# A change to a kernel

A Trainium2 kernel in raw Bass. Each change is traced through the code before it is run; then its result is given, and at the end why.

## The inputs

From the reference program:

~~~python
D_MODEL = 2048
BATCH = 1
SEQ = 256
DEPTH = 2
DEC_BATCH = 8
DEC_SEQ = 4
PAST_LEN = 2048
PAGE_SIZE = 128
MIX_WIDTH = D_MODEL
SWA_WIDTH = MIX_WIDTH // 2
RET_WIDTH = MIX_WIDTH - SWA_WIDTH
SWA_HEADS = 8
SWA_KV_HEADS = 2
SWA_HEAD_DIM = SWA_WIDTH // SWA_HEADS
WINDOW = 128
BLOCK = WINDOW
RET_HEADS = 4
RET_KEY_DIM = RET_WIDTH // RET_HEADS
RET_VAL_DIM = RET_WIDTH // RET_HEADS
RET_CHUNK = 128
ROPE_BASE = 10000.0
N_BUCKETS = 32
MAX_DISTANCE = 128
EPS = 1e-6
_FF_RAW = -(-8 * D_MODEL // 3)
D_FF = -(-_FF_RAW // 256) * 256
_SEG = (SWA_HEADS * SWA_HEAD_DIM, SWA_KV_HEADS * SWA_HEAD_DIM, SWA_KV_HEADS * SWA_HEAD_DIM,
        RET_HEADS * RET_KEY_DIM, RET_HEADS * RET_KEY_DIM, RET_HEADS * RET_VAL_DIM, RET_WIDTH)
IN_COLS = sum(_SEG)
SPLITS = tuple(int(s) for s in np.cumsum(_SEG)[:-1])
kernel_name = "hymba_swa_sink_retention_decode_step"
_drawn_inputs = setup_inputs
def setup_inputs(seed: int = 0) -> dict:
    key = jax.random.key(seed)
    ks = jax.random.split(key, 16)
    f32 = jnp.float32
    kv_shape = (DEPTH, DEC_BATCH, WINDOW, SWA_KV_HEADS, SWA_HEAD_DIM)
    return {
        "x_prompt": jax.random.normal(ks[0], (BATCH, SEQ, D_MODEL), f32),
        "x_sample": jax.random.normal(ks[1], (DEC_BATCH, DEC_SEQ, D_MODEL), f32),
        "cache_k_win": jax.random.normal(ks[2], kv_shape, f32),
        "cache_v_win": jax.random.normal(ks[3], kv_shape, f32),
        "state_ret": 0.5 * jax.random.normal(ks[4], (DEPTH, DEC_BATCH, RET_HEADS, RET_KEY_DIM, RET_VAL_DIM), f32),
        "rel_bias": 0.5 * jax.random.normal(ks[5], (N_BUCKETS, SWA_HEADS), f32),
        "w_in": jax.random.normal(ks[6], (DEPTH, D_MODEL, IN_COLS), f32) * D_MODEL ** -0.5,
        "sinks": 0.5 * jax.random.normal(ks[7], (DEPTH, SWA_HEADS), f32),
        "w_o": jax.random.normal(ks[8], (DEPTH, MIX_WIDTH, D_MODEL), f32) * MIX_WIDTH ** -0.5,
        "norm_mix": 1.0 + 0.05 * jax.random.normal(ks[9], (DEPTH, D_MODEL), f32),
        "norm_ffn": 1.0 + 0.05 * jax.random.normal(ks[10], (DEPTH, D_MODEL), f32),
        "w_gate_up": jax.random.normal(ks[11], (DEPTH, D_MODEL, 2 * D_FF), f32) * D_MODEL ** -0.5,
        "w_down": jax.random.normal(ks[12], (DEPTH, D_FF, D_MODEL), f32) * D_FF ** -0.5,
        "norm_final": 1.0 + 0.05 * jax.random.normal(ks[13], (D_MODEL,), f32),
    }
def setup_inputs(seed=0):
    import zlib
    import numpy as np
    out = dict(_drawn_inputs(seed))
    spreads = {}
    factors = {'sinks': 6.715}
    for name, (base, spread) in spreads.items():
        noise = np.random.default_rng([zlib.crc32(name.encode()), seed]).standard_normal(out[name].shape)
        drawn = base * np.exp(spread * noise) if base else spread * noise
        out[name] = __import__('jax').numpy.asarray(drawn.astype(out[name].dtype))
    for name, factor in factors.items():
        out[name] = (out[name] * factor).astype(out[name].dtype)
    return out
~~~

## The kernel

This version passes the check below. Parts that the changes do not touch are left out, as marked.

~~~python
from contextlib import ExitStack
import concourse.bass as bass
from concourse import mybir
F32 = mybir.dt.float32
F32R = mybir.dt.float32r
ACT = mybir.ActivationFunctionType
ALU = mybir.AluOpType
AX = mybir.AxisListType
P = 128
D_MODEL = 2048
DEPTH = 2
NP = 256
# ... lines 13 to 15 left out
T = NP + NS
KT = D_MODEL // P
D_FF = 5632
FT = D_FF // P
HEADS = 8
KV = 2
WIN = 128
RH = 4
# ... lines 24 to 28 left out
R_IN, R_O, R_FFN, R_DOWN = 0, 22, 30, 74
ROUNDS = 98
P_IN, P_O, P_FFN, P_DOWN = 0, 22, 30, 74
PAIRS_PER_ACC = 41
FULL = (4, 4, 4, 4)
DOWN_ROUNDS = (FULL, FULL, (4, 4, 2, 2))
CREDIT = 2
LEAD = 3
XLEN = 3 * P
# ... lines 38 to 44 left out
TABLE_COLS = _at
# ... lines 46 to 57 left out
def use_number(name, layer, group=0):
# ... lines 59 to 62 left out
    at = layer * (pre + RH * grp + post) + names.index(name)
    if part == "group":
        return at + group * grp + pre
    if part == "post":
        return at + pre + RH * grp
    return at
def hybrid_trunk(nc, xT, cache_k, cache_v, state, rel_bias, w_in, sinks, sinksT, w_o, gainsT, w_gate_up,
                 w_down, tables, onehot, yT, new_kp, new_vp, new_rp, new_ks, new_vs, new_rs):
    bias_rows = nc.dram_tensor("bias_rows", (HEADS, P, XLEN), F32)
    with ExitStack() as ctx:
        def sb(name, shape, dt=F32):
            return ctx.enter_context(nc.sbuf_tensor(name, shape, dt))
        def sem(name):
            return ctx.enter_context(nc.semaphore(name))
        x_res = sb("x_res", [P, KT, T])
        xg_hi = sb("xg_hi", [P, KT, T], F32R)
        xg_lo = sb("xg_lo", [P, KT, T], F32R)
# ... lines 80 to 82 left out
        cst = sb("cst", [P, TABLE_COLS])
        gains = sb("gains", [P, 2 * DEPTH + 1, KT])
        sink_p = sb("sink_p", [P, DEPTH, HEADS])
        sink_s = sb("sink_s", [64, DEPTH])
# ... lines 87 to 89 left out
        pair_tmp = sb("pair_tmp", [P, 2, T])
        kT = sb("kT", [P, KV, T])
# ... lines 92 to 95 left out
        cat_hi = sb("cat_hi", [P, KT, T], F32R)
        cat_lo = sb("cat_lo", [P, KT, T], F32R)
        scratch0 = nc.sbuf_base
        hid_hi = sb("hid_hi", [P, FT - KT, T], F32R)
        hid_lo = sb("hid_lo", [P, FT - KT, T], F32R)
        scratch_end = nc.sbuf_base
        at = [scratch0]
        def over(name, shape, dt=F32):
            size = 4
            for n in shape[1:]:
                size *= n
            t = nc.alloc_sbuf_tensor_at(name, shape, dt, offset=at[0])
# ... lines 108 to 115 stand in the diff
        vc = over("vc", [P, 2, PAIR])
        kcT = over("kcT", [P, 4, P])
# ... lines 118 to 123 left out
        q_rot = over("q_rot", [P, 2, T])
        vr = over("vr", [P, 2, T])
        rot_tmp = over("rot_tmp", [P, 2, T])
        gate = over("gate", [P, 2, T])
# ... lines 128 to 133 left out
        q_dec = over("q_dec", [P, 2, NS])
        q_head = over("q_head", [P, 2, NP])
# ... lines 136 to 141 stand in the diff
        def bank(name, cols, parts=P, c0=0, p0=0):
            return ps[p0:p0 + parts, BANK_OF[name], c0:c0 + cols]
        def table(name, parts=P):
            a, b = TABLES[name]
            return cst[0:parts, a:b]
        ident, ones, eps, cos, sin = (table(n) for n in ("ident", "ones", "eps", "cos", "sin"))
# ... lines 148 to 159 stand in the diff
        x_new = sem("x_new")
        xg_hi_ready = sem("xg_hi_ready")
# ... lines 162 to 202 left out
        setup_done = sem("setup_done")
        setup_filled = sem("setup_filled")
        rows_ready = sem("rows_ready")
        rows_stored = sem("rows_stored")
        setup_loaded = sem("setup_loaded")
        bias_s_loaded = sem("bias_s_loaded")
# ... lines 209 to 214 stand in the diff
            e.wait_ge(bank_read[BANK_OF[name]], use_number(name, layer, group) + 1)
        def copied(e, name, layer, group=0):
            e.wait_ge(bank_read[BANK_OF[name]], use_number(name, layer, group) + 2)
        def steady(e):
            e.sem_inc(waited, 1)
# ... lines 220 to 231 stand in the diff
                for s in range(chunks):
                    j = 2 * s + 1
                    sp.wait_ge(split_ready[j % 4], 2 * r + j // 4 + 1)
                    src = view[:, bass.ds(layer, 1), kt:kt + sizes[s], bass.ds(col, PAIR)]
                    sp.dma_start(raw[s][:, 0:sizes[s], :],
                                 src.rearrange("p l t n -> p (l t) n")).then_inc(raw_loaded[s], 16)
                    kt += sizes[s]
            with sp.Fori(0, DEPTH) as layer:
# ... lines 240 to 242 left out
                with sp.Fori(0, 4) as i:
                    load_round(r0 + 2 + i, w_in, layer, i * PAIR)
                with sp.Fori(0, RH) as g:
                    for n, col in enumerate((IN_KR, IN_QR, IN_VR, IN_GR)):
                        load_round(r0 + 6 + g * 4 + n, w_in, layer, g * PAIR + col)
                with sp.Fori(0, 8) as i:
                    load_round(r0 + R_O + i, w_o, layer, i * PAIR)
                with sp.Fori(0, FT // 2) as i:
                    load_round(r0 + R_FFN + i * 2, w_gate_up, layer, i * PAIR)
                    load_round(r0 + R_FFN + i * 2 + 1, w_gate_up, layer, i * PAIR + D_FF)
                with sp.Fori(0, 8) as i:
                    for n, sizes in enumerate(DOWN_ROUNDS):
                        load_round(r0 + R_DOWN + i * 3 + n, w_down, layer, i * PAIR, 16 * n, sizes)
            load_round(DEPTH * ROUNDS, w_in, 0, 0, chunks=2)
        @block.scalar
        def _(act):
            def split(r, j0, j1, sizes=FULL):
                for j in range(j0, j1):
                    s, q, n = j // 2, j % 4, sizes[j // 2] // 2
                    act.wait_ge(raw_loaded[s], r * 16 + 16)
                    act.wait_ge(ring_used[q], 2 * r + j // 4 + 1)
                    nc.scalar.activation(w_hi[q][:, 0:n, :], raw[s][:, n * (j % 2):n * (j % 2) + n, :],
                                         ACT.Copy).then_inc(hi_ready[q], 1)
# ... lines 266 to 280 stand in the diff
                                     scale=1.0 / D_MODEL).then_inc(bank_read[BANK_OF[name]], 1)
            def copy_out(dst, name, cols, parts=P, c0=0, done=True):
                ins = nc.scalar.activation(dst, bank(name, cols, parts, c0), ACT.Copy)
# ... lines 284 to 298 stand in the diff
                rms("rms_mix", layer)
                split(r0 + 1, LEAD, 7)
# ... lines 301 to 304 left out
                act.drain().then_inc(tok_ready, 1)
# ... lines 306 to 313 left out
                act.drain().then_inc(tok_ready, 1)
# ... lines 315 to 317 left out
                split(r0 + 6, 0, LEAD)
                with act.Fori(0, RH) as g:
# ... lines 320 to 324 left out
                    for h in range(2):
                        nc.scalar.activation(q_head[:, h:h + 1, :], qT[:, bass.ds(g + 4 * h, 1), 0:NP], ACT.Copy)
                    for h in range(2):
                        src = qT[:, 4 * h:4 * h + 4, bass.ds(g * 2 * DT + NP, 2 * DT)]
                        ins = nc.scalar.activation(
                            samp_q[:, 32 * h:32 * h + 32].rearrange("p (b h t) -> p b h t", b=2, h=4),
                            src.rearrange("p h (b t) -> p b h t", b=2), ACT.Copy)
# ... lines 332 to 357 left out
                    nc.scalar.activation(stats[0:64, 23:24], stats[0:64, 21:22], ACT.Exp,
                                         bias=sink_s[:, bass.ds(layer, 1)]).then_inc(samp_exp, 1)
# ... lines 360 to 375 left out
                    ins.then_inc(bank_read[BANK_OF["kr_tok"]], 1)
# ... lines 377 to 409 left out
                    act.drain().then_inc(rp_ready, 1)
                    act.wait_ge(gate_raw, done + 1)
                    nc.scalar.activation(gate[:], gate[:], ACT.Silu).then_inc(gate_ready, 1)
                    filled(act, "gnorm", layer, g)
                    nc.scalar.activation(rot_tmp[:, 0, :], bank("gnorm", T), ACT.Sqrt, bias=eps,
                                         scale=1.0 / PAIR).then_inc(bank_read[BANK_OF["gnorm"]], 1)
                    act.wait_ge(mixed_ready, done + 1)
                    steady(act)
                    nc.scalar.activation(cat_hi[:, bass.ds(g * 2 + HEADS, 2), :], vr[:],
                                         ACT.Copy).then_inc(cat_hi_ready, 1)
# ... lines 420 to 430 left out
                def gate_up(i, t_hi, first=False):
                    r = r0 + R_FFN + i * 2
                    n = layer * (FT // 2) + i
                    if not first:
                        split_on(r)
                    split(r + 1, LEAD, 4)
                    act.wait_ge(ffn_gate, n + 1)
                    nc.scalar.activation(pair_tmp[:], pair_tmp[:], ACT.Silu).then_inc(ffn_silu, 1)
                    split(r + 1, 4, 8)
                    split(r + 2, 0, LEAD)
                    act.wait_ge(hid_ready32, n + 1)
                    steady(act)
                    nc.scalar.activation(t_hi, pair_tmp[:], ACT.Copy).then_inc(hid_hi_ready, 1)
                gate_up(0, cat_hi[:, 0:2, :], first=True)
                with act.Fori(1, KT // 2) as i:
                    gate_up(i, cat_hi[:, bass.ds(i * 2, 2), :])
                with act.Fori(0, (FT - KT) // 2) as i:
                    gate_up(i + KT // 2, hid_hi[:, bass.ds(i * 2, 2), :])
                with act.Fori(0, 4) as i:
                    for c in range(2):
                        r = r0 + R_DOWN + i * 6 + 3 * c
                        split(r, LEAD, 8)
                        split(r + 1, 0, 8)
                        split(r + 2, 0, 8, DOWN_ROUNDS[2])
                        split(r + 3, 0, LEAD)
                        n = layer * 16 + 8 + i * 2 + c
                        act.wait_ge(x_new, n + 1)
                        residual_pair(i * 4 + 2 * c, layer * 2 + 2, n + 8)
            rms("rms_mix", DEPTH)
            for i in range(4):
                act.wait_ge(y_ready, 4 * i + 4)
                act.dma_start(yT.rearrange("(t p) n -> p t n", p=P)[:, 4 * i:4 * i + 4, :],
                              x_res[:, 4 * i:4 * i + 4, :]).then_inc(out_stored, 16)
            act.wait_ge(out_stored, 64)
        @block.vector
        def _(dve):
            def split(r, j0, j1, sizes=FULL):
                for j in range(j0, j1):
                    s, q, n = j // 2, j % 4, sizes[j // 2] // 2
                    dve.wait_ge(hi_ready[q], 2 * r + j // 4 + 1)
                    nc.vector.tensor_tensor(w_lo[q][:, 0:n, :], raw[s][:, n * (j % 2):n * (j % 2) + n, :],
                                            w_hi[q][:, 0:n, :].bitcast(F32),
                                            ALU.subtract).then_inc(split_ready[q], 1)
# ... lines 474 to 481 stand in the diff
                    ins = nc.vector.scalar_tensor_tensor(
                        xg_lo[:, bass.ds(t + c, 1), :], x_res[:, bass.ds(t + c, 1), :],
                        gains[:, norm, bass.ds(t + c, 1)],
                        xg_hi[:, bass.ds(t + c, 1), :].bitcast(F32), ALU.mult, ALU.subtract)
                ins.then_inc(xg_ready, 1)
            def reciprocal_std(name, layer):
                copied(dve, name, layer)
                nc.vector.reciprocal(rstd[:], rstd[:])
# ... lines 490 to 524 stand in the diff
                            dve.wait_ge(group_loaded, done * 48 + 48)
                        s = stats[:, 12 * h:12 * h + 12]
# ... lines 527 to 529 left out
                        nc.vector.scalar_tensor_tensor(probs[h][:, P:P + NP], bank(f"s{h}", NP, P, P), SCALE,
                                                       biasT[:, h, :], ALU.mult,
                                                       ALU.add).then_inc(bank_read[BANK_OF[f"s{h}"]], 1)
                        dve.drain()
                        nc.vector.tensor_reduce(s[:, 0:1], probs[h][:, 0:P], AX.X, ALU.max)
                        nc.vector.tensor_reduce(s[:, 1:2], probs[h][:, P:P + NP], AX.X, ALU.max)
                        dve.drain()
                        nc.vector.tensor_scalar(s[:, 2:4], s[:, 0:2], s[:, 10:11], -1.0, ALU.max,
                                                ALU.mult).then_inc(negmax_ready, 1)
                    def normalise(h):
# ... lines 540 to 542 left out
                        dve.drain()
                        nc.vector.reciprocal(s[:, 0:2], s[:, 8:10])
                        dve.drain()
# ... lines 546 to 548 left out
                    def rotate(x):
                        dve.drain()
                        nc.vector.tensor_tensor(rot_tmp[:], x[:], over_pair(cos), ALU.mult)
                        nc.vector.tensor_tensor(pair_tmp[:], x[:], over_pair(sin), ALU.mult)
                        dve.drain()
                        nc.vector.tensor_tensor(x[:, 0, :], rot_tmp[:, 0, :], pair_tmp[:, 1, :], ALU.subtract)
                        return nc.vector.tensor_tensor(x[:, 1, :], pair_tmp[:, 0, :], rot_tmp[:, 1, :], ALU.add)
                    def head_lo(h):
                        dve.wait_ge(cat_hi_ready, done * 4 + h + 1)
                        nc.vector.tensor_tensor(cat_lo[:, bass.ds(g + 4 * h, 1), 0:NP], bank(f"pv{h}", NP).unsqueeze(1),
                                                cat_hi[:, bass.ds(g + 4 * h, 1), 0:NP].bitcast(F32),
                                                ALU.subtract).then_inc(bank_read[BANK_OF[f"pv{h}"]], 1)
                    split(r, 3, 7)
                    scores(0)
                    split(r, 7, 8)
                    split(r + 1, 0, 2)
# ... lines 565 to 571 stand in the diff
                    split(r + 1, 3, 5)
                    normalise(1)
                    filled(dve, "samp_s", layer, g)
                    nc.vector.scalar_tensor_tensor(samp_p[:], bank("samp_s", P + NS, 64), SCALE, bias_s[:],
                                                   ALU.mult, ALU.add).then_inc(bank_read[BANK_OF["samp_s"]], 1)
                    dve.drain()
                    nc.vector.tensor_tensor(samp_p[:, P:P + NS], samp_p[:, P:P + NS],
                                            table("own", 64)[:, bass.ds(g * NS, NS)], ALU.add)
                    dve.drain()
                    nc.vector.tensor_reduce(stats[0:64, 20:21], samp_p[:], AX.X, ALU.max)
                    dve.drain()
                    nc.vector.tensor_scalar(stats[0:64, 21:22], stats[0:64, 20:21],
                                            sink_s[:, bass.ds(layer, 1)], -1.0, ALU.max,
# ... lines 585 to 588 left out
                    dve.drain()
                    nc.vector.reciprocal(stats[0:64, 22:23], stats[0:64, 20:21])
                    dve.drain()
# ... lines 592 to 598 stand in the diff
                    nc.vector.tensor_tensor(
                        q_dec[:], q_rot[:, :, NP:T],
# ... lines 601 to 609 left out
                                            table("decay")[:, bass.ds(g * NP, P)], ALU.mult)
                    nc.vector.tensor_tensor(ret_sT[0:NS, NP + P:], bank("ret_s", NS, NS, NP + P),
# ... lines 612 to 618 stand in the diff
                        where = [x[:, 4 * h:4 * h + 4, bass.ds(g * 2 * DT + NP, 2 * DT)].rearrange(
                            "p h (b t) -> p b h t", b=2) for x in (cat_lo, cat_hi)]
# ... lines 621 to 623 left out
                    ins.then_inc(bank_read[BANK_OF["samp_pv"]], 1)
                    dve.sem_inc(group_used, 1)
# ... lines 626 to 629 left out
                                                ALU.mult).then_inc(own_ready, 1)
                    split(r + 4, 0, LEAD)
# ... lines 632 to 638 stand in the diff
                        filled(dve, f"st{b}", layer, g)
                        if b + 2 < DB:
                            own_keys(b + 2)
                        s = st[:, 2 * b:2 * b + 2, :]
                        nc.vector.scalar_tensor_tensor(
                            s, s, table("gammaC")[:, bass.ds(g, 1)],
                            bank(f"st{b}", 512).rearrange("p (k n) -> p k n", k=2), ALU.mult,
                            ALU.add).then_inc(bank_read[BANK_OF[f"st{b}"]], 1)
                    dve.drain().then_inc(st_updated, 1)
                    copied(dve, "gnorm", layer, g)
                    nc.vector.reciprocal(rot_tmp[:, 0, :], rot_tmp[:, 0, :])
                    dve.drain()
                    for v in range(2):
                        nc.vector.tensor_tensor(vr[:, v, :], bank(f"o{v}", T), rot_tmp[:, 0, :],
                                                ALU.mult).then_inc(bank_read[BANK_OF[f"o{v}"]], 1)
                    dve.drain()
                    dve.wait_ge(gate_ready, done + 1)
                    nc.vector.tensor_tensor(vr[:], vr[:], gate[:], ALU.mult).then_inc(mixed_ready, 1)
                    dve.wait_ge(cat_hi_ready, done * 4 + 4)
# ... lines 658 to 665 stand in the diff
                    lo_of_pair(i * 4 + 2 * c, norm, n)
# ... lines 667 to 673 stand in the diff
                def gate_up(i, t_hi, t_lo, first=False):
                    r = r0 + R_FFN + i * 2
# ... lines 676 to 689 stand in the diff
                    nc.vector.tensor_tensor(t_lo, pair_tmp[:], t_hi.bitcast(F32), ALU.subtract).then_inc(hid_ready, 1)
                gate_up(0, cat_hi[:, 0:2, :], cat_lo[:, 0:2, :], first=True)
                with dve.Fori(1, KT // 2) as i:
                    gate_up(i, cat_hi[:, bass.ds(i * 2, 2), :], cat_lo[:, bass.ds(i * 2, 2), :])
                with dve.Fori(0, (FT - KT) // 2) as i:
                    gate_up(i + KT // 2, hid_hi[:, bass.ds(i * 2, 2), :], hid_lo[:, bass.ds(i * 2, 2), :])
                with dve.Fori(0, 4) as i:
                    for c in range(2):
                        r = r0 + R_DOWN + i * 6 + 3 * c
                        split(r, LEAD, 8)
# ... lines 700 to 706 stand in the diff
                                               rstd[:], ALU.mult, ALU.mult).then_inc(y_ready, 1)
        @block.tensor
        def _(pe):
            def products(r, a, x_hi, x_lo, kt0=0, kt_x=0, j0=0, j1=8, sizes=FULL, kts=KT, ready=None):
                for j in range(j0, j1):
                    s, q, n = j // 2, j % 4, sizes[j // 2] // 2
                    k0 = kt0 + sum(sizes[0:s]) + n * (j % 2)
                    if ready is not None and j % 2 == 0:
                        ready(k0, sizes[s])
                    pe.wait_ge(split_ready[q], 2 * r + j // 4 + 1 + CREDIT)
                    for t in range(n):
                        k = k0 + t
                        x = k - kt0 + kt_x
                        for c in range(2):
                            cols = slice(P * c, P * c + P)
                            out = acc[a][:, c, :]
                            nc.tensor.matmul(out, w_hi[q][:, t, cols], x_hi[:, x, :], start=(k == 0),
                                             stop=False, skip_group_check=True)
                            nc.tensor.matmul(out, w_hi[q][:, t, cols], x_lo[:, x, :], start=False,
                                             stop=False, skip_group_check=True)
                            ins = nc.tensor.matmul(out, w_lo[q][:, t, cols], x_hi[:, x, :], start=False,
                                                   stop=(k == kts - 1), skip_group_check=True)
                    ins.then_inc(ring_used[q], 1)
            def acc_free(a, layer, pair):
                pe.wait_ge(acc_read[a], layer * PAIRS_PER_ACC + pair + 1)
# ... lines 732 to 736 left out
            for q in range(4):
                pe.sem_inc(ring_used[q], 1)
# ... lines 739 to 749 stand in the diff
                    def ready(k0, size):
                        pe.wait_ge(xg_ready, layer * 16 + (k0 + size) // 2)
# ... lines 752 to 764 stand in the diff
                    nc.tensor.transpose(bank("k_tok", P, P, P * kv), kT[:, kv, P:NP], ident)
                    ins = nc.tensor.transpose(bank("k_tok", P, NS, PAIR + P * kv), kT[:, kv, NP:T], ident)
                ins.then_inc(bank_filled[BANK_OF["k_tok"]], 1)
                in_pair(r0 + 1, 1, 0, 4, 8)
                in_pair(r0 + 2, 0, 1, 0, 4)
                pe.wait_ge(qkv_ready, layer * 6 + 2)
                free(pe, "v_tok", layer)
                for b in range(2):
                    for kv in range(KV):
                        ins = nc.tensor.transpose(bank("v_tok", P, P, PAIR * b + P * kv), vr[:, kv, P * b:P * b + P],
                                                  ident)
                ins.then_inc(bank_filled[BANK_OF["v_tok"]], 1)
                in_pair(r0 + 2, 0, 1, 4, 6)
                free(pe, "v_tok_s", layer)
                for kv in range(KV):
                    ins = nc.tensor.transpose(bank("v_tok_s", P, NS, P * kv), vr[:, kv, NP:T], ident)
                ins.then_inc(bank_filled[BANK_OF["v_tok_s"]], 1)
                in_pair(r0 + 2, 0, 1, 6, 8)
                for n in range(1, 4):
                    in_pair(r0 + 2 + n, n % 2, 1 + n // 2)
                with pe.Fori(0, RH) as g:
                    done = layer * RH + g
                    r = r0 + 6 + g * 4
                    pair = g * 2 + 3
# ... lines 789 to 792 left out
                    def scores(h):
                        fill(f"s{h}")
                        nc.tensor.matmul(bank(f"s{h}", P), q_head[:, h, 0:P], kT[:, h, 0:P], start=True, stop=True)
                        is_filled(nc.tensor.matmul(bank(f"s{h}", NP, P, P), q_head[:, h, P:NP], kT[:, h, 0:NP],
# ... lines 797 to 895 left out
                    for b in range(2):
                        for d in range(2):
                            ins = nc.tensor.transpose(bank("vr_tok", P, P, PAIR * b + P * d),
                                                      vr[:, d, P * b:P * b + P], ident)
                    is_filled(ins, "vr_tok")
                    fill("vr_tok_s")
                    for d in range(2):
                        ins = nc.tensor.transpose(bank("vr_tok_s", P, NS, P * d), vr[:, d, NP:T], ident)
                    is_filled(ins, "vr_tok_s")
                    in_pair(r + 3, 1, pair + 1, 4, 8)
# ... lines 906 to 943 left out
                with pe.Fori(0, 4) as i:
# ... lines 945 to 966 stand in the diff
                    for c in range(2):
                        acc_free(c, layer, i + P_DOWN // 2)
                        r = r0 + R_DOWN + i * 6 + 3 * c
# ... lines 970 to 976 stand in the diff
        @block.gpsimd
        def _(pool):
            st_tiles = st[:].rearrange("p (b k) v -> p b k v", b=DB)
            def add_squares(n):
                pool.wait_ge(sq_ready, n + 1)
                nc.gpsimd.tensor_tensor(sq_acc[:], sq_acc[:], pair_tmp[:, 0, :], ALU.add)
                pool.drain()
                nc.gpsimd.tensor_tensor(sq_acc[:], sq_acc[:], pair_tmp[:, 1, :], ALU.add)
                pool.drain().then_inc(sq_added, 1)
            pool.dma_start(setup_hot[:, 0:XLEN], onehot).then_inc(setup_loaded, 16)
            pool.dma_start(setup_hot[0:32, XLEN:XLEN + HEADS], rel_bias).then_inc(setup_loaded, 16)
            with nc.allow_non_contiguous_dma(reason="16 sinks"):
                pool.dma_start(setup_rows[:, XLEN:XLEN + DEPTH], sinksT).then_inc(setup_loaded, 16)
            pool.dma_start(sink_p[:], sinks.rearrange("(o l) h -> o l h", o=1).to_broadcast([P, DEPTH, HEADS])
                           ).then_inc(bias_s_loaded, 16)
            pool.sem_inc(sq_added, 1)
# ... lines 993 to 998 stand in the diff
                           ).then_inc(rows_stored, 16)
            pool.wait_ge(rows_stored, 16)
            def shifted(head, col, dims):
                return bass.AP(bias_rows, head * (P * XLEN) + (P - 1 + col), dims)
            for b in range(2):
                for h in range(HEADS):
                    row = (h // 4) * 32 + b * 16 + (h % 4) * DT
                    pool.dma_start(bias_s[row:row + DT, 0:P],
                                   shifted(h, 0, [[XLEN - 1, DT], [1, P]])).then_inc(bias_s_loaded, 16)
                    pool.dma_start(bias_s[row:row + DT, P:P + NS].rearrange("p (b t) -> p b t", b=DB),
                                   shifted(h, P, [[XLEN - 1, DT], [0, DB], [1, DT]])).then_inc(bias_s_loaded, 16)
            pool.wait_ge(bias_s_loaded, 16 + 2 * 2 * HEADS * 16)
# ... lines 1011 to 1018 stand in the diff
                steady(pool)
# ... lines 1020 to 1032 left out
                pool.sem_inc(tok_left, 1)
                with pool.Fori(0, RH) as g:
# ... lines 1035 to 1040 left out
                    pool.dma_start(biasT[:], shifted(g, 0, [[XLEN - 1, P], [4 * P * XLEN, 2], [1, NP]])
                                   ).then_inc(group_loaded, 16)
                    for dst, src in ((kc, cache_k), (vc, cache_v)):
                        pool.dma_start(dst[:], src[bass.ds(layer, 1), bass.ds(g * 2, 2)].rearrange(
# ... lines 1045 to 1054 left out
                    pool.sem_inc(rp_free, 1)
# ... lines 1056 to 1060 left out
                pool.sem_inc(mixer_left, 1)
                for part in range(2):
# ... lines 1063 to 1068 left out
                    pool.drain()
                    with pool.Fori(0, KT // 2) as i:
                        add_squares(layer * 16 + 8 * part + 8 + i)
def shape_tables():
    import numpy as np
    f = np.float32
    cst = np.zeros((P, TABLE_COLS), f)
# ... lines 1076 to 1114 left out
def kernel(x_prompt, x_sample, cache_k_win, cache_v_win, state_ret, rel_bias, w_in, sinks, w_o, norm_mix,
# ... lines 1116 to 1119 left out
    cst, hot = shape_tables()
    x = np.concatenate([np.asarray(x_prompt).reshape(NP, D_MODEL), np.asarray(x_sample).reshape(NS, D_MODEL)])
    gains = np.stack([g for l in range(DEPTH) for g in (np.asarray(norm_mix)[l], np.asarray(norm_ffn)[l])]
# ... lines 1123 to 1143 left out
~~~

## The check

Each version is built for the chip and then run in the instruction-level simulator with its race detector on. The run must end, and the outputs must be finite and agree with the reference within bounds. A version can fail by a data race, a semaphore race, a deadlock, NaN or inf, wrong values, a read of memory that it has not written, or a refusal by the build. The simulator fills memory that was never written with NaN and refuses most reads of bytes that still belong to an earlier tile. The race detector takes semaphore waits and drains, with what follows from them, as order. Queue order serves between TensorE's matmuls and transposes, except in the row-tile case below; on another engine it does not order a compute instruction's write after an earlier compute instruction's read, whatever the distance. It also counts as data races, when nothing orders them, two engines on one PSUM bank and 32-partition quadrant, reads included; two matmuls from different row tiles of one tiling mode into one bank and quadrant; and two Pool instructions in which different Q7 cores both read or both write the same 16 partitions, the cores being counted from each operand's start partition. A wait on an engine's compute instruction covers its earlier compute instructions. Most reads of SBUF or PSUM bytes last written under another tensor's name are refused, padding included.

## Change 1, to the kernel above

~~~diff
--- before.py
+++ after.py
@@ -108,8 +108,6 @@
             at[0] += (size + 31) // 32 * 32
             assert at[0] <= scratch_end, (name, at[0] - scratch_end)
             return t
-        setup_hot = nc.alloc_sbuf_tensor_at("setup_hot", [33, XLEN + HEADS + DEPTH], F32, offset=scratch0)
-        setup_rows = nc.alloc_sbuf_tensor_at("setup_rows", [HEADS, XLEN + DEPTH], F32, offset=scratch0 + 2048)
         qT = over("qT", [P, HEADS, T])
         biasT = over("biasT", [P, 2, NP])
         kc = over("kc", [P, 2, PAIR])
@@ -136,6 +134,8 @@
         probs = [over(f"probs{h}", [P, NP + P]) for h in range(2)]
         pT = over("pT", [P, NP + P])
         stats = over("stats", [P, 24])
+        setup_hot = nc.alloc_sbuf_tensor_at("setup_hot", [33, XLEN + HEADS + DEPTH], F32, offset=at[0])
+        setup_rows = nc.alloc_sbuf_tensor_at("setup_rows", [HEADS, XLEN + DEPTH], F32, offset=at[0] + 2048)
         st = over("st", [P, 2 * DB, PAIR])
         ps = ctx.enter_context(nc.psum_tensor("ps", [P, 8, 512], F32))
         acc = [ps[:, 0:2, 0:T], ps[:, 2:4, 0:T]]
@@ -148,12 +148,12 @@
         def over_pair(ap):
             return ap.unsqueeze(1).to_broadcast([P, 2, ap.shape[1]])
         consts_loaded = sem("consts_loaded")
-        x_loaded = [sem(f"x_loaded{i}") for i in range(2)]
+        gains_loaded = sem("gains_loaded")
+        x_loaded = [sem(f"x_loaded{i}") for i in range(4)]
         raw_loaded = [sem(f"raw_loaded{s}") for s in range(4)]
         hi_ready = [sem(f"hi_ready{q}") for q in range(4)]
         split_ready = [sem(f"split_ready{q}") for q in range(4)]
         ring_used = [sem(f"ring_used{q}") for q in range(4)]
-        acc_full = [sem(f"acc_full{a}") for a in range(2)]
         acc_read = [sem(f"acc_read{a}") for a in range(2)]
         bank_filled = {b: sem(f"bank_filled{b}") for b in range(4, 8)}
         bank_read = {b: sem(f"bank_read{b}") for b in range(4, 8)}
@@ -209,6 +209,8 @@
         y_ready = sem("y_ready")
         out_stored = sem("out_stored")
         waited = sem("waited")
+        def multiplied(e, r):
+            e.wait_ge(ring_used[3], 2 * r + 3)
         def filled(e, name, layer, group=0):
             e.wait_ge(bank_filled[BANK_OF[name]], use_number(name, layer, group) + 1)
         def free(e, name, layer, group=0):
@@ -220,12 +222,10 @@
         block = ctx.enter_context(nc.Block())
         @block.sync
         def _(sp):
-            sp.dma_start(cst[:], tables).then_inc(consts_loaded, 16)
-            sp.dma_start(gains[:], gainsT).then_inc(consts_loaded, 16)
-            for i in range(2):
-                h = KT // 2
-                sp.dma_start(x_res[:, h * i:h * i + h, :],
-                             xT.rearrange("(t p) n -> p t n", p=P)[:, h * i:h * i + h, :]).then_inc(x_loaded[i], 16)
+            sp.dma_start(gains[:], gainsT).then_inc(gains_loaded, 16)
+            for i in range(4):
+                sp.dma_start(x_res[:, 4 * i:4 * i + 4, :],
+                             xT.rearrange("(t p) n -> p t n", p=P)[:, 4 * i:4 * i + 4, :]).then_inc(x_loaded[i], 16)
             def load_round(r, w, layer, col, kt0=0, sizes=FULL, chunks=4):
                 view = w.rearrange("l (t p) n -> p l t n", p=P)
                 kt = kt0
@@ -266,15 +266,19 @@
             def split_on(r):
                 split(r, LEAD, 8)
                 split(r + 1, 0, LEAD)
-            def residual_pair(t, norm, n):
+            def pair_hi(t, norm):
                 steady(act)
                 for c in range(2):
                     ins = nc.scalar.activation(xg_hi[:, bass.ds(t + c, 1), :], x_res[:, bass.ds(t + c, 1), :],
                                                ACT.Copy, scale=gains[:, norm, bass.ds(t + c, 1)])
                 ins.then_inc(xg_hi_ready, 1)
+            def pair_squares(t, n):
                 act.wait_ge(sq_added, n + 1)
                 steady(act)
                 nc.scalar.activation(pair_tmp[:], x_res[:, bass.ds(t, 2), :], ACT.Square).then_inc(sq_ready, 1)
+            def residual_pair(t, norm, n):
+                pair_hi(t, norm)
+                pair_squares(t, n)
             def rms(name, layer):
                 filled(act, name, layer)
                 nc.scalar.activation(rstd[:], bank(name, T), ACT.Sqrt, bias=eps,
@@ -284,15 +288,21 @@
                 if done:
                     ins.then_inc(bank_read[BANK_OF[name]], 1)
                 return ins
-            act.wait_ge(consts_loaded, 32)
+            act.dma_start(cst[:], tables).then_inc(consts_loaded, 16)
+            act.wait_ge(gains_loaded, 16)
+            for i in range(4):
+                act.wait_ge(x_loaded[i], 16)
+                pair_hi(4 * i, 0)
+                pair_hi(4 * i + 2, 0)
+                if i < LEAD:
+                    split(0, i, i + 1)
+            with act.Fori(0, KT // 2) as i:
+                pair_squares(i * 2, i)
+            act.wait_ge(consts_loaded, 16)
             act.wait_ge(setup_filled, 1)
-            nc.scalar.activation(setup_rows[:, 0:XLEN], ps[0:HEADS, 4, 0:XLEN], ACT.Copy).then_inc(rows_ready, 1)
-            nc.scalar.activation(sink_s[:], ps[0:64, 5, 0:DEPTH], ACT.Copy).then_inc(setup_done, 1)
-            act.wait_ge(x_loaded[0], 16)
-            act.wait_ge(x_loaded[1], 16)
-            with act.Fori(0, KT // 2) as i:
-                residual_pair(i * 2, 0, i)
-            split(0, 0, LEAD)
+            nc.scalar.activation(setup_rows[:, 0:XLEN], ps[0:HEADS, 4, 0:XLEN], ACT.Copy).then_inc(bank_read[4], 1)
+            nc.scalar.activation(sink_s[:], ps[0:64, 5, 0:DEPTH], ACT.Copy).then_inc(bank_read[5], 1)
+            act.drain().then_inc(rows_ready, 1)
             with act.Fori(0, DEPTH) as layer:
                 r0 = layer * ROUNDS
                 split_on(r0)
@@ -474,8 +484,6 @@
             def split_on(r):
                 split(r, LEAD, 8)
                 split(r + 1, 0, LEAD)
-            def acc_wait(a, layer, pair):
-                dve.wait_ge(acc_full[a], layer * PAIRS_PER_ACC + pair + 1)
             def lo_of_pair(t, norm, n):
                 dve.wait_ge(xg_hi_ready, n + 1)
                 for c in range(2):
@@ -490,35 +498,38 @@
                 dve.drain()
             for q in range(4):
                 dve.sem_inc(split_ready[q], CREDIT)
-                dve.sem_inc(bank_read[4 + q], 1)
             for a in range(2):
                 dve.sem_inc(acc_read[a], 1)
+            for b in (6, 7):
+                dve.sem_inc(bank_read[b], 1)
             dve.sem_inc(group_used, 1)
-            dve.wait_ge(consts_loaded, 32)
             nc.vector.memset(setup_hot[32:33, XLEN:XLEN + HEADS], 1.0).then_inc(setup_done, 1)
-            with dve.Fori(0, KT // 2) as i:
-                lo_of_pair(i * 2, 0, i)
-            split(0, 0, LEAD)
+            dve.wait_ge(gains_loaded, 16)
+            for i in range(4):
+                lo_of_pair(4 * i, 0, 2 * i)
+                lo_of_pair(4 * i + 2, 0, 2 * i + 1)
+                if i < LEAD:
+                    split(0, i, i + 1)
+            dve.wait_ge(consts_loaded, 16)
             with dve.Fori(0, DEPTH) as layer:
                 r0 = layer * ROUNDS
                 split_on(r0)
                 reciprocal_std("rms_mix", layer)
-                def evacuate(dst, a, n):
-                    acc_wait(a, layer, n)
+                def evacuate(dst, a, r):
+                    multiplied(dve, r)
                     return nc.vector.tensor_tensor(dst, acc[a], over_pair(rstd[:]), ALU.mult)
-                evacuate(kT[:], 0, 0).then_inc(acc_read[0], 1)
+                evacuate(kT[:], 0, r0).then_inc(acc_read[0], 1)
                 dve.drain().then_inc(qkv_ready, 1)
                 split_on(r0 + 1)
-                evacuate(vr[:], 1, 0).then_inc(acc_read[1], 1)
+                evacuate(vr[:], 1, r0 + 1).then_inc(acc_read[1], 1)
                 dve.drain().then_inc(qkv_ready, 1)
                 for n in range(4):
                     split_on(r0 + 2 + n)
-                    evacuate(qT[:, 2 * n:2 * n + 2, :], n % 2, 1 + n // 2).then_inc(acc_read[n % 2], 1)
+                    evacuate(qT[:, 2 * n:2 * n + 2, :], n % 2, r0 + 2 + n).then_inc(acc_read[n % 2], 1)
                     dve.drain().then_inc(qkv_ready, 1)
                 with dve.Fori(0, RH) as g:
                     done = layer * RH + g
                     r = r0 + 6 + g * 4
-                    pair = g * 2 + 3
                     def scores(h):
                         filled(dve, f"s{h}", layer, g)
                         if h == 0:
@@ -565,7 +576,7 @@
                     scores(1)
                     normalise(0)
                     split(r + 1, 2, 3)
-                    acc_wait(0, layer, pair)
+                    multiplied(dve, r)
                     nc.vector.scalar_tensor_tensor(k_rot[:], acc[0], KSCALE, over_pair(rstd[:]), ALU.mult,
                                                    ALU.mult).then_inc(acc_read[0], 1)
                     rotate(k_rot).then_inc(kr_ready, 1)
@@ -592,7 +603,7 @@
                     nc.vector.tensor_scalar(samp_p[:], samp_p[:], stats[0:64, 22:23], None,
                                             ALU.mult).then_inc(samp_probs, 1)
                     split(r + 2, 0, 3)
-                    evacuate(q_rot[:], 1, pair).then_inc(acc_read[1], 1)
+                    evacuate(q_rot[:], 1, r + 1).then_inc(acc_read[1], 1)
                     head_lo(0)
                     rotate(q_rot)
                     dve.drain()
@@ -612,7 +623,7 @@
                                             table("decay_s", NS)[:, bass.ds(g * NS, NS)],
                                             ALU.mult).then_inc(bank_read[BANK_OF["ret_s"]], 1)
                     split(r + 3, 1, 3)
-                    evacuate(vr[:], 0, pair + 1).then_inc(acc_read[0], 1)
+                    evacuate(vr[:], 0, r + 2).then_inc(acc_read[0], 1)
                     dve.drain().then_inc(vr_ready, 1)
                     dve.wait_ge(cat_hi_ready, done * 4 + 3)
                     for h in range(2):
@@ -632,7 +643,7 @@
                     copied(dve, "kr_tok_s", layer, g)
                     own_keys(0)
                     own_keys(1)
-                    evacuate(gate[:], 1, pair + 1).then_inc(acc_read[1], 1)
+                    evacuate(gate[:], 1, r + 3).then_inc(acc_read[1], 1)
                     dve.drain().then_inc(gate_raw, 1)
                     dve.wait_ge(state_loaded, done * 32 + 32)
                     for b in range(DB):
@@ -658,8 +669,8 @@
                     nc.vector.tensor_tensor(cat_lo[:, bass.ds(g * 2 + HEADS, 2), :], vr[:],
                                             cat_hi[:, bass.ds(g * 2 + HEADS, 2), :].bitcast(F32),
                                             ALU.subtract).then_inc(cat_ready, 1)
-                def add_to_residual(a, pair, i, c, n, norm):
-                    acc_wait(a, layer, pair)
+                def add_to_residual(a, r, i, c, n, norm):
+                    multiplied(dve, r)
                     xs = x_res[:, bass.ds(i * 4 + 2 * c, 2), :]
                     nc.vector.tensor_tensor(xs, acc[a], xs, ALU.add).then_inc(acc_read[a], 1)
                     dve.drain().then_inc(x_new, 1)
@@ -667,7 +678,7 @@
                 with dve.Fori(0, 4) as i:
                     for c in range(2):
                         split_on(r0 + R_O + i * 2 + c)
-                        add_to_residual(c, i + P_O // 2, i, c, layer * 16 + i * 2 + c + 8, layer * 2 + 1)
+                        add_to_residual(c, r0 + R_O + i * 2 + c, i, c, layer * 16 + i * 2 + c + 8, layer * 2 + 1)
                 split(r0 + R_FFN, LEAD, 8)
                 split(r0 + R_FFN + 1, 0, LEAD)
                 reciprocal_std("rms_ffn", layer)
@@ -676,14 +687,14 @@
                     n = layer * (FT // 2) + i
                     if not first:
                         split_on(r)
-                    evacuate(pair_tmp[:], 0, i + P_FFN // 2).then_inc(acc_read[0], 1)
+                    evacuate(pair_tmp[:], 0, r).then_inc(acc_read[0], 1)
                     dve.drain().then_inc(ffn_gate, 1)
                     split(r + 1, 3, 6)
                     dve.wait_ge(ffn_silu, n + 1)
                     nc.vector.tensor_tensor(pair_tmp[:], pair_tmp[:], over_pair(rstd[:]), ALU.mult)
                     split(r + 1, 6, 8)
                     split(r + 2, 0, 3)
-                    acc_wait(1, layer, i + P_FFN // 2)
+                    multiplied(dve, r + 1)
                     nc.vector.tensor_tensor(pair_tmp[:], acc[1], pair_tmp[:], ALU.mult).then_inc(acc_read[1], 1)
                     dve.drain().then_inc(hid_ready32, 1)
                     dve.wait_ge(hid_hi_ready, n + 1)
@@ -700,7 +711,7 @@
                         split(r + 1, 0, 8)
                         split(r + 2, 0, 8, DOWN_ROUNDS[2])
                         split(r + 3, 0, LEAD)
-                        add_to_residual(c, i + P_DOWN // 2, i, c, layer * 16 + 8 + i * 2 + c + 8, layer * 2 + 2)
+                        add_to_residual(c, r + 2, i, c, layer * 16 + 8 + i * 2 + c + 8, layer * 2 + 2)
             reciprocal_std("rms_mix", DEPTH)
             for t in range(KT):
                 nc.vector.scalar_tensor_tensor(x_res[:, t, :], x_res[:, t, :], gains[:, 2 * DEPTH, t:t + 1],
@@ -739,11 +750,11 @@
             pe.sem_inc(down_done, 1)
             pe.wait_ge(setup_done, 1)
             pe.wait_ge(setup_loaded, 48)
+            pe.wait_ge(consts_loaded, 16)
             nc.tensor.matmul(ps[0:HEADS, 4, 0:XLEN], setup_hot[:, XLEN:XLEN + HEADS], setup_hot[:, 0:XLEN],
                              start=True, stop=True)
             nc.tensor.matmul(ps[0:64, 5, 0:DEPTH], table("head_rows", HEADS), setup_rows[:, XLEN:XLEN + DEPTH],
                              start=True, stop=True).then_inc(setup_filled, 1)
-            pe.wait_ge(setup_done, 2)
             with pe.Fori(0, DEPTH) as layer:
                 r0 = layer * ROUNDS
                 def in_pair(r, a, n, j0=0, j1=8, first=False):
@@ -752,13 +763,11 @@
                     if j0 == 0:
                         acc_free(a, layer, n)
                     products(r, a, xg_hi, xg_lo, j0=j0, j1=j1, ready=ready if first else None)
-                    if j1 == 8:
-                        pe.drain().then_inc(acc_full[a], 1)
-                in_pair(r0, 0, 0, 0, 4, first=True)
-                in_pair(r0, 0, 0, 4, 8, first=True)
+                in_pair(r0, 0, 0, first=True)
+                in_pair(r0 + 1, 1, 0, 0, 2)
                 pe.wait_ge(sq_added, layer * 16 + 8 + 1)
                 sum_partitions("rms_mix", layer, [sq_acc[:]])
-                in_pair(r0 + 1, 1, 0, 0, 4)
+                in_pair(r0 + 1, 1, 0, 2, 4)
                 pe.wait_ge(qkv_ready, layer * 6 + 1)
                 free(pe, "k_tok", layer)
                 for kv in range(KV):
@@ -945,22 +954,19 @@
                     for c in range(2):
                         acc_free(c, layer, i + P_O // 2)
                         products(r0 + R_O + i * 2 + c, c, cat_hi, cat_lo)
-                        pe.drain().then_inc(acc_full[c], 1)
                 def ffn_ready(k0, size):
                     pe.wait_ge(xg_ready, layer * 16 + 8 + (k0 + size) // 2)
                 acc_free(0, layer, P_FFN // 2)
                 products(r0 + R_FFN, 0, xg_hi, xg_lo, ready=ffn_ready)
-                pe.drain().then_inc(acc_full[0], 1)
+                acc_free(1, layer, P_FFN // 2)
+                products(r0 + R_FFN + 1, 1, xg_hi, xg_lo, j1=2)
                 pe.wait_ge(sq_added, layer * 16 + 16 + 1)
                 sum_partitions("rms_ffn", layer, [sq_acc[:]])
-                acc_free(1, layer, P_FFN // 2)
-                products(r0 + R_FFN + 1, 1, xg_hi, xg_lo)
-                pe.drain().then_inc(acc_full[1], 1)
+                products(r0 + R_FFN + 1, 1, xg_hi, xg_lo, j0=2)
                 with pe.Fori(1, FT // 2) as i:
                     for c in range(2):
                         acc_free(c, layer, i + P_FFN // 2)
                         products(r0 + R_FFN + i * 2 + c, c, xg_hi, xg_lo)
-                        pe.drain().then_inc(acc_full[c], 1)
                 def hid_wait(k0, size):
                     pe.wait_ge(hid_ready, layer * (FT // 2) + (k0 + size) // 2)
                 with pe.Fori(0, 4) as i:
@@ -970,7 +976,6 @@
                         products(r, c, cat_hi, cat_lo, kts=FT, ready=hid_wait)
                         products(r + 1, c, hid_hi, hid_lo, 16, 0, kts=FT, ready=hid_wait)
                         products(r + 2, c, hid_hi, hid_lo, 32, 16, sizes=DOWN_ROUNDS[2], kts=FT, ready=hid_wait)
-                        pe.drain().then_inc(acc_full[c], 1)
                 pe.sem_inc(down_done, 1)
             pe.wait_ge(sq_added, DEPTH * 16 + 8 + 1)
             sum_partitions("rms_mix", DEPTH, [sq_acc[:]])
@@ -993,6 +998,8 @@
             pool.sem_inc(rp_free, 1)
             nc.gpsimd.memset(sq_acc[:], 0.0)
             pool.drain()
+            with pool.Fori(0, KT // 2) as i:
+                add_squares(i)
             pool.wait_ge(rows_ready, 1)
             pool.dma_start(bass.AP(bias_rows, 0, [[P * XLEN, HEADS], [XLEN, P], [1, XLEN]]),
                            setup_rows[:, 0:XLEN].unsqueeze(1).to_broadcast([HEADS, P, XLEN])
@@ -1011,8 +1018,6 @@
             for w_new, w_old in ((new_ks, cache_k), (new_vs, cache_v)):
                 pool.dma_start(w_new[:, :, 0:WIN - DT].rearrange("l b w k d -> (l b) (w k d)"),
                                w_old[:, :, DT:WIN].rearrange("l b w k d -> (l b) (w k d)")).then_inc(state_stored, 16)
-            with pool.Fori(0, KT // 2) as i:
-                add_squares(i)
             with pool.Fori(0, DEPTH) as layer:
                 pool.wait_ge(down_done, layer + 1)
                 pool.wait_ge(tok_ready, layer * 2 + 1)
~~~

### Trace

1. Hunks in order.
 - `setup_hot` and `setup_rows` move from `scratch0` to the start of `st`.
 - `acc_full` is dropped, `gains_loaded` is added, and `x_loaded` grows to 4.
 - `multiplied` is added on `ring_used[3]`.
 - SP loads gains and four quarters of x. ACT loads `cst`.
 - The ACT prologue is reordered and releases banks 4 and 5. `rows_ready` moves to a drain.
 - DVE seeds only banks 6 and 7, and its prologue is interleaved. Every accumulator wait becomes `multiplied`.
 - PE gains a `consts_loaded` wait and loses `setup_done` 2 and the drains. Both rms sums move past chunks 0 and 1 of the next round.
 - Pool runs the first eight `add_squares` before `rows_ready`.

2. Setup memory. `setup_hot` takes (384+8+2)*4 = 1576 bytes, below 2048. `setup_rows` ends at 2048+1544 = 3592. `st` is asserted inside the scratch and covers 2*DB*256*4 bytes, 16384 if DB is 8. Do `qT`, `biasT`, `kc`, `probs` or `stats` touch the setup bytes now? They end at or below `at[0]`, so they do not. `st_tiles` is defined on Pool, which points to Pool DMAs; the load lines themselves are left out. Pool passes `rows_stored` 16 first, so the DMA read of `setup_rows` is over. It also passes `rows_ready`, which follows `setup_filled`, so both setup matmuls are over. The first overwrite under the name `st` is therefore ordered.

3. Writers before the setup matmuls. The DVE memset covers partition 32, columns 384..391, signalled by `setup_done` 1. Three Pool DMAs give `setup_loaded` 48. The memset and the `rel_bias` DMA (partitions 0..31) are disjoint. `table("head_rows", HEADS)` needs `cst`; DVE used to wait for constants before its memset and no longer does. The new `pe.wait_ge(consts_loaded, 16)` supplies that order. The only printed increment is ACT's one DMA, 16, and all three printed waits say 16.

4. Gains and x. ACT waits `gains_loaded` 16 and `x_loaded[i]` 16, then does pairs 4i and 4i+2. DVE waits for gains, then `xg_hi_ready` 2i+1 and 2i+2, which follow ACT's x wait. Trip 0 gives counts 1, 2; trip 3 gives 7, 8. PE waits `xg_ready` up to (12+4)//2 = 8. All 16 tiles are covered. `bass.ds` with a plain integer already occurs in `load_round(DEPTH * ROUNDS, w_in, 0, 0, chunks=2)`.

5. Prologue splits. j = 0, 1, 2 come on i = 0, 1, 2. ACT needs `ring_used[q]` at 1, which PE posts before any setup wait. DVE needs `hi_ready[q]` at 1. The squares follow: ACT trip 0 needs `sq_added` 1 (Pool's initial increment), trip 7 needs 8, and Pool ends at 9. Does Pool block ACT by waiting for `rows_ready` first? Its squares loop now precedes that wait, and ACT copies rows after its own loop. PE reaches `setup_filled` without ACT compute, only with its `cst` DMA. No cycle forms.

6. Bank seeds. Banks 4 and 5 get their first `bank_read` increment from ACT's copies, banks 6 and 7 from DVE. Every later count is unchanged. `free` for use 0 waits for 1, so PE cannot write bank 4 or 5 while ACT reads it; no later release can come before that fill. `sum_partitions` is left out, so its own `free` call is unseen, while `free(pe, "k_tok", layer)` is printed.

7. `sink_s`. With `setup_done` 2 gone, who orders DVE's read in the group? ACT drains after writing it, then executes `rms`. DVE's `copied` waits for that rms increment, and a wait on an engine's compute instruction covers its earlier compute instructions. ACT's own `Exp` bias read lies after ACT's drain.

8. `multiplied`. `ring_used[3]` starts at 1 and gains one at j=3 and one at j=7 of each round, so after round r it is 1+2(r+1) = 2r+3. Round 0 gives 3, round 97 gives 197, round 195 gives 393. Down rounds with sizes (4,4,2,2) still have eight chunks. The j=7 increment is on the last matmul; the Trainium skill's TensorE page says matmuls complete in program order and that a semaphore on the last is sound. The accumulator is therefore whole without the drain.

9. Round mapping. kT is r0, acc 0; vr is r0+1, acc 1; q pairs are r0+2+n, acc n%2. A group has r, r+1, r+2, r+3 on acc 0, 1, 0, 1, matching k, q, v, gate. O uses r0+22+2i+c. FFN uses r and r+1. Down ends at r+2 of r0+74+6i+3c; the last is r0+97. Overwrite protection stays with `acc_free` and unchanged `acc_read` increments. PE and DVE thus never share an accumulator bank concurrently.

10. Moved mix sum. PE needs chunks 0 and 1 of r0+1: `split_ready[0]` >= 2+1+2 = 5, made of 2 credits, two from r0 and one from r0+1. ACT and DVE both run `split_on(r0)`, including r0+1 chunks 0..2, before `rms` and `reciprocal_std`. ACT's chunk 0 needs `ring_used[0]` 3, reached after r0's chunks 0 and 4. Chunk 3 comes after rms on ACT and after kT's evacuation on DVE, and neither waits for PE beyond the sum. The open group in banks 2 and 3 is unaffected because the sum uses bank 4.

11. Moved FFN sum. `acc_free(1, layer, 15)` needs `acc_read[1]` at 16 in layer 0: 1 seed plus 15 earlier pairs, the last from O trip 3. DVE splits chunks 0..2 of R_FFN+1 before `reciprocal_std`. ACT's matching order is in left-out lines 420 to 430; its `gate_up` starts at LEAD, so chunks 0..2 come earlier, but their place relative to rms is unseen. `products(..., j0=2)` recomputes k0 = 4 with FULL sizes, and `start` occurs only at k=0.

12. Removed drains as protection for input buffers. `xg_hi` is rewritten after `x_new`, which follows `multiplied` for an O or down round and hence all earlier PE reads. `cat_hi[:, 0:2]` is rewritten after `hid_ready32`, past the O rounds. The Pool line clearing `sq_acc` is left out. `pair_tmp` is next written by DVE only after rms, which follows `sq_added` 9.

13. Weighing. No printed line leaves a race or cycle. The riskiest new access is DVE's read of `acc[a]` without PE's drain; `multiplied` at 2r+3 closes it exactly. The residual risk is the unseen ACT order before `rms_ffn` and the body of `sum_partitions`. The forecast is a pass.

Verdict before the run: it passes the check (chance of passing: 87 in 100).

### Result

The version passed the check.

## Why change 1 passed

A near version failed with a data race:

~~~text
RaceCondition: Single-core race (core 0)
WRITE(qT_51) without proper synchronization with prior op READ(setup_rows_50) that updates rows_stored to 16, but this WRITE only waited on rows_stored >= 0. The prior op is SDMA packets on SWDGE queue 0 (qPoolDynamic) engines 0,1,2,3,4,5,6,7 (#4 on engine 0).
Prior Instruction I-6699 :  PL DMACopy wait:S[rows_ready]>=1 out=[dt.float32@bias_rows_set:[[384, 1024], [1, 1], [1, 384]]] in=[dt.float32@setup_rows_50_set:[[386, 8], [0, 128], [1, 384]]] queue=qPoolDynamic mode=Copy oob_is_err=True cce_op=AluOpType.bypass single_packet=False ant_dge_precooked=False  update:S[rows_stored]+=16
[cut]
~~~

From that version to this one:

~~~diff
--- before.py
+++ after.py
@@ -109,6 +109,4 @@
             assert at[0] <= scratch_end, (name, at[0] - scratch_end)
             return t
-        setup_hot = nc.alloc_sbuf_tensor_at("setup_hot", [33, XLEN + HEADS + DEPTH], F32, offset=scratch0)
-        setup_rows = nc.alloc_sbuf_tensor_at("setup_rows", [HEADS, XLEN + DEPTH], F32, offset=scratch0 + 2048)
         qT = over("qT", [P, HEADS, T])
         biasT = over("biasT", [P, 2, NP])
@@ -137,4 +135,6 @@
         pT = over("pT", [P, NP + P])
         stats = over("stats", [P, 24])
+        setup_hot = nc.alloc_sbuf_tensor_at("setup_hot", [33, XLEN + HEADS + DEPTH], F32, offset=at[0])
+        setup_rows = nc.alloc_sbuf_tensor_at("setup_rows", [HEADS, XLEN + DEPTH], F32, offset=at[0] + 2048)
         st = over("st", [P, 2 * DB, PAIR])
         ps = ctx.enter_context(nc.psum_tensor("ps", [P, 8, 512], F32))
~~~

The easiest place to break was the overlay of the setup tensors. In the kernel before the change, `add_squares` ran after `pool.wait_ge(rows_stored, 16)`. PE's `pe.wait_ge(sq_added, layer * 16 + 8 + 1)` and DVE's `reciprocal_std("rms_mix", layer)` thus held every qT write behind the DMA that reads `setup_rows`. The change moves the eight `add_squares` ahead of `pool.wait_ge(rows_ready, 1)`, so that chain no longer covers the DMA.

The near version kept `offset=scratch0 + 2048`, which puts `setup_rows` at bytes 2048 to 3592 of the scratch, inside qT (at least 8 * 256 * 4 = 8192 bytes). The message names exactly this pair: WRITE(qT_51) against the Pool DMA's READ(setup_rows_50), with `rows_stored` waited only to 0. The writer is likely DVE's `evacuate(qT[:, 2 * n:2 * n + 2, :], n % 2, r0 + 2 + n)`; the cut text does not show it.

This version allocates at `offset=at[0]`, just before `st`, so qT and the early tensors share no setup bytes. The first write to `st` is likely a Pool DMA past `rows_stored` 16; its line is left out. The deciding rule is the check's: a compute instruction's write to reused bytes that a DMA reads needs a semaphore wait or drain chain, and the message confirms it.

On a chip. No chip run of this version is shown, and a pass in the simulator leaves that open.

The trace in hindsight. The forecast was right. Step 2 decided it: the setup bytes now lie under `st`, clear of qT, and Pool passes `rows_stored` 16 first. It did not record that the moved `add_squares` had carried qT's old protection, and step 13 ranked the accumulator read as riskier. Steps 2, 6, 11 and 12 leaned on left-out lines: the first `st` write, the body of `sum_partitions`, ACT's order before `rms_ffn`, and the `sq_acc` clear. The pass settles these for the simulator only.

To carry over. When work moves ahead of a wait on a DMA, list every later write that reached that wait only through the moved work's semaphore. Then check whether any of them lands on bytes the DMA still reads under an overlaid tensor.
